# A change to a kernel

A Trainium2 kernel in Tile. Each change is traced through the code before it is run; then its result is given, and at the end why.

## The inputs

From the reference program:

~~~python
D_MODEL = 1024
BATCH = 1
SEQ = 256
DEPTH = 2
GRID_W = 64
CTX_LEN = 256
N_MIXERS = 2
RET_HEADS = 4
RET_QK_DIM = D_MODEL // RET_HEADS
RET_V_DIM = 2 * D_MODEL // RET_HEADS
RET_CHUNK = 128
NAT_HEAD_DIM = 32
NAT_HEADS = D_MODEL // NAT_HEAD_DIM
NAT_WIN_ROWS = 8
NAT_WIN_COLS = 16
MLP_HIDDEN = 4 * D_MODEL
ROPE_BASE = 10000.0
LN_EPS = 1e-5
DN_ALPHA = (2.0 * DEPTH) ** 0.25
DN_BETA = (8.0 * DEPTH) ** -0.25
N_RET_LAYERS = (DEPTH + 1) // 2
N_NAT_LAYERS = DEPTH // 2
kernel_name = 'hybrid_retention_natten_dit'
_drawn_inputs = setup_inputs
def setup_inputs(seed: int = 0) -> dict:
    key = jax.random.key(seed)
    ks = jax.random.split(key, 17)
    f32 = jnp.float32
    def nrm(k, shape, scale):
        return jax.random.normal(k, shape, f32) * scale
    qk_w = RET_HEADS * RET_QK_DIM
    v_w = RET_HEADS * RET_V_DIM
    base_decay = jnp.log(-jnp.log(1.0 - 2.0 ** (-5.0 - jnp.arange(RET_HEADS, dtype=f32))))
    return {
        'x': nrm(ks[0], (BATCH, SEQ, D_MODEL), 1.0),
        'c': nrm(ks[1], (BATCH, D_MODEL), 1.0),
        'ctx': nrm(ks[2], (BATCH, CTX_LEN, D_MODEL), 1.0),
        'c_ctx': nrm(ks[3], (D_MODEL,), 1.0),
        'ada_w': nrm(ks[4], (DEPTH, D_MODEL, 6 * D_MODEL), 0.5 * D_MODEL ** -0.5),
        'ada_b': nrm(ks[5], (DEPTH, 6 * D_MODEL), 0.02),
        'ret_w_in': nrm(ks[6], (N_RET_LAYERS, D_MODEL, 2 * qk_w + 2 * v_w), D_MODEL ** -0.5),
        'ret_w_o': nrm(ks[7], (N_RET_LAYERS, v_w, D_MODEL), DN_BETA * v_w ** -0.5),
        'ret_decay': base_decay + nrm(ks[8], (N_RET_LAYERS, 2, RET_HEADS), 0.1),
        'nat_w_in': nrm(ks[9], (N_NAT_LAYERS, D_MODEL, 3 * D_MODEL), D_MODEL ** -0.5),
        'nat_w_o': nrm(ks[10], (N_NAT_LAYERS, D_MODEL, D_MODEL), DN_BETA * D_MODEL ** -0.5),
        'nat_rpb': nrm(ks[11], (N_NAT_LAYERS, NAT_HEADS, 2 * NAT_WIN_ROWS - 1, 2 * NAT_WIN_COLS - 1), 0.1),
        'mlp_w1': nrm(ks[12], (DEPTH, D_MODEL, MLP_HIDDEN), D_MODEL ** -0.5),
        'mlp_w2': nrm(ks[13], (DEPTH, MLP_HIDDEN, D_MODEL), DN_BETA * MLP_HIDDEN ** -0.5),
        'ln_g': 1.0 + nrm(ks[14], (DEPTH, 2, D_MODEL), 0.02),
        'ln_b': nrm(ks[15], (DEPTH, 2, D_MODEL), 0.02),
    }
def setup_inputs(seed=0):
    import zlib
    import numpy as np
    out = dict(_drawn_inputs(seed))
    spreads = {}
    factors = {'ada_b': 3.274, 'nat_rpb': 64.0}
    for name, (base, spread) in spreads.items():
        noise = np.random.default_rng([zlib.crc32(name.encode()), seed]).standard_normal(out[name].shape)
        drawn = base * np.exp(spread * noise) if base else spread * noise
        out[name] = jnp.asarray(drawn.astype(out[name].dtype))
    for name, factor in factors.items():
        out[name] = (out[name] * factor).astype(out[name].dtype)
    return out
~~~

## The kernel

This version passes the check below. Parts that the changes do not touch are left out, as marked.

~~~python
import math
from contextlib import ExitStack
import numpy as np
import concourse.bass as bass
import concourse.tile as tile
from concourse import mybir
from concourse._compat import with_exitstack
F32 = mybir.dt.float32
F32R = mybir.dt.float32r
AF = mybir.ActivationFunctionType
ALU = mybir.AluOpType
PSUM = bass.MemoryType.PSUM
DRAM = bass.MemoryType.DRAM
P = 128
D = 1024
KC = D // P
NT = 512
NLAT = 256
GRID_W = 64
# ... lines 20 to 49 left out
    row = np.arange(NLAT // GRID_W).astype(f)
    col = np.arange(GRID_W).astype(f)
    inv2 = inv[p % 64]
    for nm, ax in (("row", row), ("col", col)):
# ... lines 54 to 63 left out
        self.tc, self.engine, self.on = tc, engine, on
# ... lines 65 to 94 left out
):
    nc = tc.nc
    pe, act, dve, pool, sp = (
        InOrder(tc, getattr(nc, e), e in PIN)
        for e in ("tensor", "scalar", "vector", "gpsimd", "sync")
    )
    ec = ctx.enter_context
    WB = 5
    cpool = ec(tc.tile_pool(name="cpool", bufs=1))
    rawp = ec(tc.tile_pool(name="rawp", bufs=4))
    hip = ec(tc.tile_pool(name="hip", bufs=WB))
    lop = ec(tc.tile_pool(name="lop", bufs=WB))
    smp = ec(tc.tile_pool(name="smp", bufs=4))
    scp = ec(tc.tile_pool(name="scp", bufs=8))
    arena = ec(tc.tile_pool(name="arena", bufs=1))
    dram = ec(tc.tile_pool(name="dram", bufs=1, space=DRAM))
    psp = ec(tc.tile_pool(name="psp", bufs=8, space=PSUM))
    uid = [0]
    def nm(s):
        uid[0] += 1
        return f"{s}_{uid[0]}"
    def bank(s="ps"):
        return psp.tile([P, 512], F32, tag="ps", name=nm(s))
    def slot(i, shape, dt, s):
        return arena.tile(shape, dt, tag=f"s{i}", name=nm(s))
    def scr(s, dt=F32):
        return scp.tile([P, 512], dt, tag="scr", name=nm(s))
    def tsl(t):
        return slice(t * P, (t + 1) * P)
    def split(raw_ap, hi_ap, lo_ap, eng=None):
        act.copy(out=hi_ap, in_=raw_ap)
        (eng or dve).tensor_sub(out=lo_ap, in0=raw_ap, in1=hi_ap.bitcast(F32))
    def mm3(o, a, b, start, stop):
        (ah, al), (bh, bl) = a, b
        pe.matmul(o, lhsT=ah, rhs=bh, start=start, stop=False)
        pe.matmul(o, lhsT=ah, rhs=bl, start=False, stop=False)
        pe.matmul(o, lhsT=al, rhs=bh, start=False, stop=stop)
# ... lines 132 to 185 left out
    def take(n, ahead=WB):
        first = taken[0]
        while len(units) < min(first + max(n, ahead), len(specs)):
            src, k, ncol = specs[len(units)]
            raw = rawp.tile([P, k, ncol], F32, tag="raw", name=nm("raw"))
            sp.dma_start(out=raw[:], in_=src.rearrange("(k p) n -> p k n", p=P))
            hi = hip.tile([P, k, ncol], F32R, tag="hi", name=nm("hi"))
            lo = lop.tile([P, k, ncol], F32R, tag="lo", name=nm("lo"))
            split(raw[:], hi[:], lo[:])
            units.append((hi, lo))
        taken[0] = first + n
        return units[first : first + n]
    cst = cpool.tile([P, CONSTS.shape[1]], F32, tag="cst", name="cst")
    crow = cpool.tile([96, P], F32, tag="crow", name="crow")
    sp.dma_start(out=crow[0:8, :], in_=c.rearrange("a (k p) -> (a k) p", p=P))
    act.dma_start(out=crow[8:16, :], in_=c_ctx.rearrange("(k p) -> k p", p=P))
    sp.dma_start(out=cst[:], in_=consts)
    act.dma_start(out=crow[16:48, :], in_=ln_g.rearrange("l i (k p) -> (l i k) p", p=P))
    act.dma_start(out=crow[48:80, :], in_=ln_b.rearrange("l i (k p) -> (l i k) p", p=P))
    def cv(name, p0=0, p1=P):
        o, w = CONST_COLS[name]
        return cst[p0:p1, o : o + w]
    ident = cv("ident")
    lnT = cpool.tile([P, 2, 2, 2, KC], F32, tag="lnT", name="lnT")
    cT = cpool.tile([P, KC, 16, 2], F32, tag="cT", name="cT")
    scol = cpool.tile([P, 2, KC], F32, tag="scol", name="scol")
# ... lines 212 to 225 left out
    RR = [cpool.tile([P, 2, D], F32, tag=f"R{t}", name=f"R{t}") for t in range(2)]
    R = [RR[t // 2][:, t % 2, :] for t in range(4)]
# ... lines 228 to 230 left out
    onecol = cpool.tile([P, 33], F32, tag="onecol", name="onecol")
    pool.memset(onecol[:], 0.0)
    pool.memset(onecol[:, 1:2], 1.0)
    mods = {}
    grow = {}
    for l in range(2):
        for w in range(2):
            mods[l, w] = cpool.tile([P, 2, KC, 2], F32, tag=f"mod{l}{w}", name=f"mod{l}{w}")
            grow[l, w] = dram.tile([2, D], F32, tag=f"grow{l}{w}", name=f"grow{l}{w}")
    def ada_load(l, k, offs):
        raw = rawp.tile([P, 2, 512], F32, tag="raw", name=nm("rawa"))
        w_ap = ada_w[l]
        sp.dma_start(
            out=raw[:],
            in_=bass.AP(
                w_ap.tensor,
                w_ap.offset + k * P * 6 * D + offs[0],
                [[6 * D, P], [offs[1] - offs[0], 2], [1, 512]],
            ),
        )
        return raw
    def ada_quarter_load(i, ss):
        raws = []
        for kh in range(2):
            raw = slot(ss[kh], [P, 2, 4, 256], F32, "rawq")
            for s in range(2):
                w_ap = ada_w[0][512 * kh : 512 * kh + 512, s * D + 256 * i : s * D + 256 * i + 256]
                sp.dma_start(out=raw[:, s], in_=w_ap.rearrange("(k p) n -> p k n", p=P))
            raws.append(raw)
        return raws
    def ada_bias(l, offs, nb):
        brow = smp.tile([P, 256], F32, tag="brow", name=nm("brow"), bufs=1)
        ab = ada_b[l]
        for i in range(2):
            sp.dma_start(
                out=brow[64 * i : 64 * i + 64, :nb],
                in_=bass.AP(ab.tensor, ab.offset + offs[i], [[nb, 2], [0, 32], [1, nb]]),
            )
        return brow
    def ada_mm(pr, k, nb, rhs):
        lhsT = cT[:, k, :, :].rearrange("p a t -> p (a t)")
        for j in range(4):
            pe.matmul(
                pr[32 * j : 32 * j + 32, 0:nb],
                lhsT=lhsT,
                rhs=rhs(j),
                start=(k == 0),
# ... lines 278 to 287 stand in the diff
                lhsT=row[:, i * P : (i + 1) * P],
                rhs=cv("sel"),
                start=True,
                stop=True,
            )
        m = mods[l, w]
        for s in range(2):
# ... lines 295 to 300 stand in the diff
            [(0, 0, 2), (0, 1, 0), (0, 1, 1), (0, 1, 2)]
            + [(1, 0, 0), (1, 0, 1), (1, 0, 2), (1, 1, 0), (1, 1, 1), (1, 1, 2)]
# ... lines 303 to 355 stand in the diff
                        )
            yield
    bgs = bg_stream()
    bg_done = [0]
    bg_max = [33]
    def bg(n=1):
        for _ in range(n):
            if bg_done[0] < bg_max[0]:
                bg_done[0] += 1
                next(bgs, None)
    def bg_until(n):
        while bg_done[0] < n:
            bg()
    def load_gate(l, w, nt=2):
        G = cpool.tile([P, 2, D], F32, tag="G", name=nm("G"))
        gt = grow[l, w]
        for t in range(nt):
            act.dma_start(out=G[:, t, :], in_=gt[t : t + 1, :].broadcast_to([P, D]))
        return G
    hTh = cpool.tile([P, KC, NT], F32R, tag="hTh", name="hTh")
    hTl = cpool.tile([P, KC, NT], F32R, tag="hTl", name="hTl")
    def hs(k, a, b):
        return hTh[:, k, a:b], hTl[:, k, a:b]
    def mod_pt(src, half):
        pt = bank("pt")
        for i in range(4):
            pe.transpose(pt[:, tsl(i)], src[:, tsl(4 * half + i)], ident)
        return pt
    def mod_aff(pt, half, t, A, B):
        tmp = scr("aff")
        for i in range(4):
            k = 4 * half + i
            a, b = A[:, k, t // 2 : t // 2 + 1], B[:, k, t // 2 : t // 2 + 1]
            if half == 0:
                dve.tensor_scalar(
                    out=tmp[:, tsl(i)], in0=pt[:, tsl(i)], scalar1=a, scalar2=b, op0=ALU.mult, op1=ALU.add
                )
            else:
                act.activation(out=tmp[:, tsl(i)], in_=pt[:, tsl(i)], func=AF.Identity, scale=a, bias=b)
        return tmp
    def mod_split(tmp, half, t, eng):
        ks = slice(4 * half, 4 * half + 4)
        split(tmp[:].rearrange("p (k t) -> p k t", k=4), hTh[:, ks, tsl(t)], hTl[:, ks, tsl(t)], eng)
    def modulate(src, t, A, B):
        pts = [mod_pt(src, half) for half in range(2)]
        for half in range(2):
            tmp = mod_aff(pts[half], half, t, A, B)
# ... lines 403 to 412 left out
    def ln_tiles(gb, l, i, scaled=True):
        for a in range(2):
            if scaled:
                r = ((a * 2 + l) * 2 + i) * KC
                src = lns[r : r + KC, :].rearrange("(o k) p -> o (k p)", o=1)
            else:
                src = (ln_g, ln_b)[a][l, i : i + 1, :]
# ... lines 420 to 434 left out
    def shift_of(mv, r):
        nmr = smp.tile([P, 1], F32, tag="nmr", name=nm("nmr"))
        dve.tensor_scalar(
            out=nmr[:], in0=mv[:, 0:1], scalar1=r[:], scalar2=-1.0, op0=ALU.mult, op1=ALU.mult
        )
        return nmr
# ... lines 441 to 443 left out
    def center(t, half, mv, r, xn, shift=None):
        sl = slice(half * 512, (half + 1) * 512)
# ... lines 446 to 452 left out
    def residual(t, xn, gb):
        pool.on = True
        pool.tensor_mul(out=R[t], in0=xn, in1=gb[:, 0, :])
        pool.tensor_add(out=R[t], in0=R[t], in1=gb[:, 1, :])
        pool.on = False
    def gated(ps, t, half, G):
        tmp = scr("acc")
        dve.tensor_mul(out=tmp[:], in0=ps[:], in1=G[:, t // 2, half * 512 : (half + 1) * 512])
        return tmp
    def add_to(t, half, tmp, eng):
        sl = slice(half * 512, (half + 1) * 512)
        eng.tensor_add(out=R[t][:, sl], in0=R[t][:, sl], in1=tmp[:])
    def accumulate(ps, t, half, G, fast=False):
        add_to(t, half, gated(ps, t, half, G), dve if fast else pool)
    S_TH, S_TL, S_VH, S_VL, S_GS, S_SH, S_SL, S_T0, S_T1 = range(9)
    pq = [bank("pq") for _ in range(2)]
    pv = [bank("pv") for _ in range(4)]
    AQ = ((S_GS, S_SH), (S_SL, S_VH))
    def quarter_loads(i):
        raws = ada_quarter_load(i, AQ[i % 2])
        for a, src in enumerate((x, ctx_in)):
            cols = slice(256 * i, 256 * i + 256)
            sp.dma_start(out=RR[a][:, :, cols], in_=src[0][:, cols].rearrange("(t p) c -> p t c", p=P))
        return raws
# ... lines 477 to 485 stand in the diff
            out=lgn[:, 0], in_=ret_decay[0].rearrange("(o d) h -> o (d h)", o=1).broadcast_to([P, 8])
        )
        act.activation(out=lgn[:, 0], in_=lgn[:, 0], func=AF.Exp)
        pool.tensor_scalar_mul(out=lgn[:, 0], in0=lgn[:, 0], scalar1=-1.0)
        pool.tensor_scalar_mul(out=lgn[:, 1], in0=lgn[:, 0], scalar1=256.0)
        lgm = cpool.tile([P, 4], F32, tag="lgm", name="lgm")
        pool.tensor_scalar_mul(out=lgm[:], in0=lgn[:, 0, 4:8], scalar1=-1.0)
        dt = slot(S_VL, [P, 5, 384], F32, "dt")
        sp.dma_start(out=dt[:, 0], in_=dist)
        pool.tensor_scalar_max(out=dt[:, 1], in0=dt[:, 0], scalar1=0.0)
        for i, op in ((2, ALU.min), (3, ALU.is_ge), (4, ALU.is_le)):
            pool.tensor_scalar(
                out=dt[:, i], in0=dt[:, 0], scalar1=0.0, scalar2=-1.0 if i == 2 else 1.0 / 16.0,
                op0=op, op1=ALU.mult,
            )
        return lgn, lgm, dt
    def make_strip(h, lgn, lgm, dt):
        e = [scr("e")[:, :384] for _ in range(4)]
        lf, lb = lgn[:, 0, h : h + 1], lgn[:, 0, 4 + h : 5 + h]
        act.activation(out=e[0], in_=dt[:, 1], func=AF.Exp, scale=lf)
        act.activation(out=e[1], in_=dt[:, 2], func=AF.Exp, scale=lb)
        act.activation(out=e[2], in_=dt[:, 0], func=AF.Exp, scale=lf, bias=lgn[:, 1, h : h + 1])
        act.activation(
            out=e[3], in_=dt[:, 0], func=AF.Exp, scale=lgm[:, h : h + 1], bias=lgn[:, 1, 4 + h : 5 + h]
# ... lines 510 to 514 left out
        dve.tensor_scalar_mul(out=strip(h)[:, 0], in0=e[2], scalar1=1.0 / 16.0)
    raws = quarter_loads(0)
    brows = slot(S_T1, [P, 4, P], F32, "brows")
    for j in range(4):
        act.dma_start(
            out=brows[32 * j : 32 * j + 32],
            in_=bass.AP(
                ada_b.tensor,
                ada_b.offset + (j // 2) * D + (j % 2) * P,
                [[0, 32], [256, 4], [1, P]],
            ),
        )
    pr = bank("pada")
# ... lines 528 to 534 stand in the diff
            raws = quarter_loads(i + 1)
        if i == 0:
            tabs = strip_tables()
        m = mods[0, 0]
        for k in (2 * i, 2 * i + 1):
            pt = bank("pt")
            for t in range(4):
                pe.transpose(pt[:, tsl(t)], R[t][:, tsl(k)], ident)
            tmp = scr("aff")
            dve.tensor_scalar(
                out=tmp[:, :NLAT], in0=pt[:, :NLAT], scalar1=m[:, 1, k, 0:1], scalar2=m[:, 0, k, 0:1],
                op0=ALU.mult, op1=ALU.add,
            )
            act.activation(
                out=tmp[:, NLAT:], in_=pt[:, NLAT:], func=AF.Identity, scale=m[:, 1, k, 1:2], bias=m[:, 0, k, 1:2]
            )
            split(tmp[:], hTh[:, k, :], hTl[:, k, :])
        for kk in range(2):
            k = 2 * i + kk
            wh, wl = wq
            for dc in range(2):
                mm3(pq[dc][:], (wh[:, kk, tsl(dc)], wl[:, kk, tsl(dc)]), hs(k, 0, NT), k == 0, k == KC - 1)
            wh, wl = wv
            for t in range(4):
                mm3(pv[t][:], hs(k, t * P, (t + 1) * P), (wh[:, kk, :], wl[:, kk, :]), k == 0, k == KC - 1)
        act.on = dve.on = True
        for h in ((), (0,), (1,), (2, 3))[i]:
            make_strip(h, *tabs)
        act.on = dve.on = False
        if i < 3:
            pr = bank("pada")
            for kh in range(2):
                quarter_ada(pr, raws, kh)
    for a in range(2):
        dve.tensor_scalar_mul(out=RR[a][:], in0=RR[a][:], scalar1=ALPHA)
    pe.on = sp.on = False
    cosr = cv("cosrow").unsqueeze(2).broadcast_to([P, 4, 64])
    cosc = cv("coscol").unsqueeze(1).broadcast_to([P, 4, 64])
    def sin_ap(dc, p0, p1):
        if dc == 0:
            return cv("sinrow", p0, p1).unsqueeze(2).broadcast_to([64, 4, 64])
        return cv("sincol", p0, p1).unsqueeze(1).broadcast_to([64, 4, 64])
    def rotate(pb, th, tl):
        for dc in range(2):
            ps = pb[dc]
            lat = ps[:, :NLAT].rearrange("p (r c) -> p r c", r=4)
            t12 = scr("t12")
            t1 = t12[:, :NLAT].rearrange("p (r c) -> p r c", r=4)
            t2 = t12[:, NLAT:].rearrange("p (r c) -> p r c", r=4)
            act.copy(out=th[:, dc, NLAT:], in_=ps[:, NLAT:])
            dve.tensor_mul(out=t1, in0=lat, in1=cosr if dc == 0 else cosc)
            dve.tensor_mul(out=t2[0:64], in0=lat[64:128], in1=sin_ap(dc, 64, 128))
            dve.tensor_mul(out=t2[64:128], in0=lat[0:64], in1=sin_ap(dc, 0, 64))
# ... lines 588 to 594 stand in the diff
            for dc in range(2):
# ... lines 596 to 602 stand in the diff
            act.copy(out=vh[:, t, :], in_=pv[t][:])
            dve.tensor_sub(out=vl[:, t, :], in0=pv[t][:], in1=vh[:, t, :].bitcast(F32))
    G1 = None
    for h in range(RH):
        last = h == RH - 1
        if h == 0:
            qkh = slot(S_TH, [P, 4, NT], F32R, "qkh")
            qkl = slot(S_TL, [P, 4, NT], F32R, "qkl")
            vh = slot(S_VH, [P, 4, DV], F32R, "vh")
# ... lines 612 to 618 stand in the diff
            proj_T(qkh[:, 0:2], qkl[:, 0:2])
            proj_T(qkh[:, 2:4], qkl[:, 2:4])
            vh = slot(S_VH, [P, 4, DV], F32R, "vh")
            vl = slot(S_VL, [P, 4, DV], F32R, "vl")
            pv = [bank("pv") for _ in range(4)]
            for u in range(4):
                ((wh, wl),) = take(1)
                for t in range(4):
# ... lines 627 to 633 stand in the diff
        gs = slot(S_GS, [P, 4, DV], F32, "gs")
        gu = take(4)
        def gate(t):
            pg = bank("pg")
            for k in range(KC):
                wh, wl = gu[k // 2]
                mm3(pg[:], hs(k, t * P, (t + 1) * P), (wh[:, k % 2, :], wl[:, k % 2, :]), k == 0, k == KC - 1)
                if h == 0 and k == 3:
                    bg()
            return pg
        def masked_scores():
            hi = slot(S_SH, [P, 3 * 512], F32R, "sh")
            lo = slot(S_SL, [P, 3 * 512], F32R, "sl")
            res = []
            o = 0
            for sc in range(4):
                w = NT if sc >= 2 else NLAT
                pS = bank("pS")
                for dc in range(2):
                    mm3(
                        pS[:, :w],
                        (kh[:, dc, tsl(sc)], kl[:, dc, tsl(sc)]),
                        (qh[:, dc, 0:w], ql[:, dc, 0:w]),
                        dc == 0,
                        dc == 1,
                    )
                off = P - (sc % 2) * P
                tmp = scr("sm")
                if sc >= 2:
                    dve.tensor_mul(
                        out=tmp[:].rearrange("p (a t) -> p a t", a=2),
# ... lines 665 to 673 left out
        if h == 0:
            pg = gate(0)
# ... lines 676 to 678 left out
            pg = gate(1)
            act.activation(out=gs[:, 1, :], in_=pg[:], func=AF.Silu)
        else:
            S = masked_scores()
            for t in range(2):
                pg = gate(t)
# ... lines 685 to 687 left out
        for t in range(4):
            po = bank("po")
            scs = list(range(4)) if t < 2 else [2, 3]
            for i, sc in enumerate(scs):
                a, b = S[sc]
                mm3(po[:], (a[:, tsl(t)], b[:, tsl(t)]), (vh[:, sc, :], vl[:, sc, :]), i == 0, i == len(scs) - 1)
            bs = smp.tile([P, 6], F32, tag="st", name=nm("bs"))
            dve.bn_stats(out=bs[:], in_=po[:])
            mv = smp.tile([P, 2], F32, tag="mv", name=nm("mv"))
            dve.bn_aggr(out=mv[:], in_=bs[:])
            r = rstd_of(mv)
            on = scr("on")[:] if t < 2 else gs[:, t, :]
            dve.tensor_scalar(
                out=on, in0=po[:], scalar1=mv[:, 0:1], scalar2=r[:], op0=ALU.subtract, op1=ALU.mult
            )
            if t < 2:
                pool.tensor_mul(out=gs[:, t, :], in0=on, in1=gs[:, t, :])
        oh = slot(S_TH, [P, 4, NT], F32R, "oh")
        ol = slot(S_TL, [P, 4, NT], F32R, "ol")
        def to_oT(t):
            pT = bank("pT")
            for i in range(4):
                pe.transpose(pT[:, tsl(i)], gs[:, t, tsl(i)], ident)
            pv_ = pT[:].rearrange("p (k t) -> p k t", k=4)
            act.copy(out=oh[:, :, tsl(t)], in_=pv_)
            dve.tensor_sub(out=ol[:, :, tsl(t)], in0=pv_, in1=oh[:, :, tsl(t)].bitcast(F32))
        for t in (2, 3):
            pg = gate(t)
            sg = scr("sg")
            act.activation(out=sg[:], in_=pg[:], func=AF.Silu)
            pool.tensor_mul(out=gs[:, t, :], in0=sg[:], in1=gs[:, t, :])
            to_oT(t - 2)
            bg()
        if G1 is None:
            bg_until(9)
            G1 = load_gate(0, 0)
        def tok_mm(t, half, us):
            pw = bank("pw")
            for k in range(4):
                wh, wl = us[k // 2]
                mm3(pw[:], (oh[:, k, tsl(t)], ol[:, k, tsl(t)]), (wh[:, k % 2, :], wl[:, k % 2, :]), k == 0, k == 3)
            return pw
        def tok(t, half, us):
            accumulate(tok_mm(t, half, us), t, half, G1)
        if not last:
            for half in range(2):
                us = take(2)
                for t in range(4):
                    tok(t, half, us)
                    if half == 0 and t < 2:
                        to_oT(t + 2)
                    elif t % 2 == 1:
                        bg()
        else:
            bg_until(33)
            wus = take(4)
            wus = (wus[:2], wus[2:])
            gb = slot(S_VL, [P, 2, D], F32, "gb")
            ln_tiles(gb, 0, 0)
            A, B = fold(0, 0, 0, 1)
            xns = []
            for i in range(2):
                xn2 = slot((S_VH, S_GS)[i], [P, 2, D], F32, "xn")
                xns += [xn2[:, 0, :], xn2[:, 1, :]]
            def proj(t, half):
                return gated(tok_mm(t, half, wus[half]), t, half, G1)
            def white(t, mv, r):
                act.activation(out=xns[t], in_=R[t], func=AF.Identity, scale=r[:], bias=shift_of(mv, r)[:])
# ... lines 756 to 760 left out
            for e in ORDER:
                e.on = True
            add_to(0, 0, proj(0, 0), pool)
            to_oT(2)
            add_to(0, 1, proj(0, 1), dve)
# ... lines 766 to 768 left out
            m0 = moments(0)
            add_to(1, 0, proj(1, 0), pool)
            white(0, *m0)
            tmp = proj(1, 1)
            p0 = turn(0)
# ... lines 774 to 782 left out
            tmp = proj(2, 1)
            p1 = turn(1)
# ... lines 785 to 806 left out
    HS = [S_T0, S_T1, S_SH, S_SL, S_TH, S_TL, S_GS, S_VH]
    LAT, ALL, CTX = slice(0, NLAT), slice(0, NT), slice(NLAT, NT)
    def mm1(us, sl, pb, ks=range(KC)):
        for i in range(2):
            for k in ks:
                wh, wl = us[k // 4]
# ... lines 813 to 816 left out
    G2 = None
    rpb_flat = nat_rpb.rearrange("a h r c -> a (h r c)")
    for hf in range(2):
# ... lines 820 to 825 left out
        if hf == 0:
# ... lines 827 to 832 left out
            mm1(us, LAT, pbs[0], range(4, KC))
# ... lines 834 to 836 left out
            us += take(2, 2)
            mm1(us[2:4], LAT, pbs[1], range(0, 4))
            p3 = turn(3)
            mm1(us[2:4], LAT, pbs[1], range(4, KC))
            f3 = affine(3, p3)
            take(0, 1)
            for half in range(2):
                mod_split(f3[half], half, 3, dve)
            for fp in range(2):
                evac1(pbs[fp], LAT, hts[fp])
            for e in ORDER:
                e.on = False
            for t in range(4):
                residual(t, xns[t], gb)
            for fp in range(2):
                mm1(us[2 * fp : 2 * fp + 2], CTX, pbs[fp])
                evac1(pbs[fp], CTX, hts[fp])
            hid += hts
        bg_max[0] = 73
        for fp in range(len(hid), 8):
            ht = hslot(fp)
            pb = [bank("p1") for _ in range(2)]
            us = take(2)
            mm1(us, ALL, pb)
            dve.on = hf == 0
            evac1(pb, ALL, ht)
            dve.on = False
            hid.append(ht)
            if hf:
                bg(2)
            if hf == 0 and fp < 6:
                ps_ = slice(16 * (fp - 2), 16 * (fp - 1))
                sp.dma_start(out=rpb_copies[ps_, :], in_=rpb_flat.broadcast_to([16, NRPB]))
        if G2 is None:
            G2 = load_gate(0, 1)
        for half in range(2):
            last = hf == 1 and half == 1
            pb = [bank("p2") for _ in range(4)]
            def mm2(t, u, un):
                wh, wl = un
                for kk in range(2):
                    k = 2 * u + kk
                    ht = hid[u]
                    mm3(
                        pb[t][:], (ht[:, kk, 0, tsl(t)], ht[:, kk, 1, tsl(t)]), (wh[:, kk, :], wl[:, kk, :]),
                        k == 0, k == 15,
                    )
            nheld = 4 if last else 0
            for u in range(8 - nheld):
                (un,) = take(1)
                for t in range(4):
                    mm2(t, u, un)
                bg()
            if not last:
                for t in range(4):
                    accumulate(pb[t], t, half, G2)
                continue
            bg_until(73)
            bg_max[0] = 200
            held = take(4)
            gb = slot(S_VL, [P, 2, D], F32, "gb")
            ln_tiles(gb, 0, 1)
            A, B = fold(0, 1, 1, 0)
            xns = []
            for t in range(4):
                if t % 2 == 0:
                    xn2 = slot(HS[t // 2], [P, 2, D], F32, "xn")
                xns.append(xn2[:, t % 2, :])
                for i in range(4):
# ... lines 906 to 914 stand in the diff
    wm = cv("wmask").unsqueeze(1).broadcast_to([P, 12, 64])
    qds = [dram.tile([4, 2, HD, NLAT], F32, tag=f"qd{g}", name=f"qd{g}") for g in range(8)]
    kds = [dram.tile([4, 2, HD, NT], F32, tag=f"kd{g}", name=f"kd{g}") for g in range(8)]
    N_Q, N_K0, N_K1, N_V, N_B, N_P0, N_P1 = S_GS, S_SH, S_SL, S_TH, S_TL, S_VH, S_T1
    N_OH, N_OL = S_T0, S_VL
    q3 = {}
    k3 = {}
    nq = [0]
    nus = {}
    def project(kind, g):
        w, ds = (NLAT, qds) if kind == "q" else (NT, kds)
        if g % 2 == 0:
            nus[kind] = take(2)
        us = nus[kind]
        i = g % 2
        pb = bank("pn")
        for k in range(KC):
            wh, wl = us[k // 4]
            mm3(pb[:, :w], (wh[:, k % 4, tsl(i)], wl[:, k % 4, tsl(i)]), hs(k, 0, w), k == 0, k == KC - 1)
        hi, lo = scr("nhi", F32R), scr("nlo", F32R)
# ... lines 935 to 937 left out
        else:
            tmp = scr("qs")
            dve.tensor_scalar_mul(out=tmp[:, :w], in0=pb[:, :w], scalar1=QS)
            split(tmp[:, :w], hi[:, :w], lo[:, :w])
        for a, src in enumerate((hi, lo)):
# ... lines 943 to 961 left out
    def project_v(half, t):
        if t == 0:
            vu[0] = take(4)
        ps = bank("pnv")
        for k in range(KC):
            wh, wl = vu[0][k // 2]
            mm3(ps[:], hs(k, t * P, (t + 1) * P), (wh[:, k % 2, :], wl[:, k % 2, :]), k == 0, k == KC - 1)
        act.copy(out=vtile(t, half), in_=ps[:])
    def load_bias(hp):
# ... lines 971 to 974 left out
        for r in range(2):
            for i in range(2):
                src = bass.AP(
# ... lines 978 to 993 left out
    def scores(g, jp):
        if jp == 0:
            sums[g] = (
                smp.tile([P, 2, 4], F32, tag="mn", name=nm("mn"), bufs=2),
                smp.tile([P, 2, 4], F32, tag="sums", name=nm("sums"), bufs=2),
# ... lines 999 to 1001 left out
        for j, qt, ps in todo:
            pe.matmul(ps[:], lhsT=q3[g][:, j, tsl(qt)], rhs=k3[g][:, j, :], start=True, stop=True)
        for j, qt, ps in todo:
            s = scr("s")
            dve.tensor_tensor_reduce(
# ... lines 1007 to 1009 left out
                scale=1.0,
# ... lines 1011 to 1073 left out
    G1 = load_gate(1, 0, 1)
# ... lines 1075 to 1092 left out
        wh, wl = un
        oTh, oTl = oTs[0]
        for kk in range(2):
# ... lines 1096 to 1137 left out
    xn2 = slot(N_K0, [P, 2, D], F32, "xn")
    gb = slot(N_K1, [P, 2, D], F32, "gb")
    ln_tiles(gb, 1, 0)
    A, B = fold(1, 0, 1, 1)
# ... lines 1142 to 1147 left out
        e.on = True
# ... lines 1149 to 1159 left out
    shift = shift_of(mv0, r0)
# ... lines 1161 to 1170 left out
    shift = shift_of(mv1, r1)
# ... lines 1172 to 1177 left out
        e.on = False
    for t in range(2):
        residual(t, xn2[:, t, :], gb)
    G2 = load_gate(1, 1, 1)
# ... lines 1182 to 1184 left out
    for kh in range(2):
        for f2 in range(2):
            mm1(us4[2 * f2 : 2 * f2 + 2], LAT, pbs[f2], range(4 * kh, 4 * kh + 4))
    for f4 in range(8):
        ht = slot(HS1[f4], [P, 4, 2, NLAT], F32R, "hid1")
        for f2 in range(2):
            if f4 == 0:
                pb = pbs[f2]
            else:
                us = take(2)
                pb = [bank("p1") for _ in range(2)]
# ... lines 1196 to 1202 left out
    def mm2b(t, half, u, un, only=None):
        wh, wl = un
        for i, (ps, cols) in enumerate(parts[t, half]):
# ... lines 1206 to 1223 left out
    held = take(4)
    for e in (pe, act, dve, pool):
        e.on = True
    st1 = scr("st1")[:, :24].rearrange("p (q s) -> p q s", q=4)
    def quarter(q):
        return slice(256 * q, 256 * q + 256)
    gq = {}
    def gate_quarter(q):
        ps = parts[1, q // 2][(q // 2) * (q % 2)][0][:, quarter(q % 2)]
        gq[q] = scr("acc")
        dve.tensor_mul(out=gq[q][:, :256], in0=ps, in1=G2[:, 0, quarter(q)])
    def add_quarter(q):
        dve.tensor_add(out=R[1][:, quarter(q)], in0=R[1][:, quarter(q)], in1=gq[q][:, :256])
    def stat_quarter(q):
        dve.bn_stats(out=st1[:, q, :], in_=R[1][:, quarter(q)])
    def store(t, sl):
        sp.dma_start(out=out[0, tsl(t), sl], in_=xn2[:, t, sl])
    def last_norm(t, a, sl, mv, r):
        xn = xn2[:, t, sl]
        dve.scalar_tensor_tensor(
            out=xn,
            in0=xn if a else R[t][:, sl],
            scalar=r[:] if a else mv[:, 0:1],
            in1=gb[:, a, sl],
            op0=ALU.mult if a else ALU.subtract,
            op1=ALU.add if a else ALU.mult,
        )
        if a:
            store(t, sl)
    def gain_offset(t, sl):
        xn = xn2[:, t, sl]
        pool.tensor_mul(out=xn, in0=xn, in1=gb[:, 0, sl])
        pool.tensor_add(out=xn, in0=xn, in1=gb[:, 1, sl])
        store(t, sl)
    for half in range(2):
        for u in range(14, 16):
            mm2b(0, half, u, held[2 * (u - 14) + half])
# ... lines 1261 to 1280 stand in the diff
    m1 = moments(1)
    last_norm(0, 1, quarter(0), *m0)
    gain_offset(0, quarter(1))
    for a in range(2):
        for half in range(2):
            last_norm(1, a, slice(512 * half, 512 * half + 512), *m1)
_INS = [
    "x", "c", "ctx", "c_ctx", "ada_w", "ada_b", "ret_w_in", "ret_w_o", "ret_decay",
    "nat_w_in", "nat_w_o", "nat_rpb", "mlp_w1", "mlp_w2", "ln_g", "ln_b",
]
_OUTS = [((1, 256, 1024), "float32")]
def kernel(**inputs):
# ... lines 1293 to 1301 left out
    for name, a in named:
        arrays[f"in_{name}_dram"] = a
        args.append(nc.dram_tensor(f"in_{name}_dram", a.shape, _mybir.dt.from_np(a.dtype), kind="ExternalInput").ap())
    for i, (shape, dtype) in enumerate(_OUTS):
        dt = _mybir.dt.from_np(_np.dtype(dtype))
        args.append(nc.dram_tensor(f"out_{i}_dram", shape, dt, kind="ExternalOutput").ap())
# ... lines 1308 to 1311 left out
~~~

## The check

Each version is built for the chip and then run in the instruction-level simulator with its race detector on. The run must end, and the outputs must be finite and agree with the reference within bounds. A version can fail by a data race, a semaphore race, a deadlock, NaN or inf, wrong values, a read of memory that it has not written, or a refusal by the build. The simulator fills memory that was never written with NaN and refuses most reads of bytes that still belong to an earlier tile. Tile gives a tile its slot at its first write; tiles of one tag take their slots in the order in which the code first writes them, while other ready work may be reordered; a deadlock over slots is found when the kernel is built. The race detector takes semaphore waits and drains, with what follows from them, as order. Queue order serves between TensorE's matmuls and transposes, except in the row-tile case below; on another engine it does not order a compute instruction's write after an earlier compute instruction's read, whatever the distance. It also counts as data races, when nothing orders them, two engines on one PSUM bank and 32-partition quadrant, reads included; two matmuls from different row tiles of one tiling mode into one bank and quadrant; and two Pool instructions in which different Q7 cores both read or both write the same 16 partitions, the cores being counted from each operand's start partition. A wait on an engine's compute instruction covers its earlier compute instructions. Most reads of SBUF or PSUM bytes last written under another tensor's name are refused, padding included.

## Change 1, to the kernel above

~~~diff
--- before.py
+++ after.py
@@ -278,10 +278,13 @@
                 stop=(k == KC - 1),
                 tile_position=(0, 32 * j),
             )
-    def ada_columns(l, w, pr, brow, nb, c0):
+    def ada_row(pr, brow, nb, p0=0, p1=P, row=None):
+        if row is None:
+            row = smp.tile([P, 256], F32, tag="row", name=nm("row"), bufs=1)
+        dve.tensor_add(out=row[p0:p1, :nb], in0=pr[p0:p1, 0:nb], in1=brow[p0:p1, :nb])
+        return row
+    def ada_columns(l, w, pr, row, nb, c0):
         ni = nb // P
-        row = smp.tile([P, 256], F32, tag="row", name=nm("row"), bufs=1)
-        dve.tensor_add(out=row[:, :nb], in0=pr[:, 0:nb], in1=brow[:, :nb])
         for i in range(ni):
             pe.matmul(
                 pr[:, 256 + 8 * i : 264 + 8 * i],
@@ -295,6 +298,32 @@
             src = pr[:, 256 : 256 + 8 * ni].rearrange("p (i s j t) -> p s j i t", i=ni, s=2, j=2)[:, s]
             dst = m[:, s, c0 : c0 + 2 * ni, :].rearrange("p (j i) t -> p j i t", i=ni)
             dve.tensor_scalar_add(out=dst, in0=src, scalar1=float(s))
+    def on_pe(l, w, part):
+        return (l, w, part) in ((0, 0, 2), (1, 1, 2))
+    def bg_load(l, w, part, offs, n):
+        if l == 1 or w == 0:
+            return ada_load(l, n, offs)
+        raw = rawp.tile([P, 2, 512], F32, tag="raw", name=nm("rawa"))
+        w_ap = ada_w[l][256 * (n % 4) : 256 * (n % 4) + 256, offs[n // 4] : offs[n // 4] + 512]
+        sp.dma_start(out=raw[:], in_=w_ap.rearrange("(k p) n -> p k n", p=P))
+        return raw
+    def weigh(acc, raw, t, k, first):
+        col = scol[:, t, k : k + 1]
+        if first:
+            dve.tensor_scalar_mul(out=acc, in0=raw, scalar1=col)
+        else:
+            dve.scalar_tensor_tensor(out=acc, in0=raw, scalar=col, in1=acc, op0=ALU.mult, op1=ALU.add)
+    def fold_rows(pr, js, nt, src):
+        for t in range(nt):
+            for i, j in enumerate(js):
+                pe.matmul(
+                    pr[32 * j : 32 * j + 32, 0:256],
+                    lhsT=onecol[:, 1 - t : 33 - t],
+                    rhs=src(t)[:, i * 256 : (i + 1) * 256],
+                    start=(t == 0),
+                    stop=(t == nt - 1),
+                    tile_position=(0, 32 * j),
+                )
     def bg_stream():
         plan = []
         for l, w, part in (
@@ -303,53 +332,49 @@
         ):
             sh, sc, g = 3 * w * D, (3 * w + 1) * D, (3 * w + 2) * D
             offs = (sh + 512 * part, sc + 512 * part) if part < 2 else (g, g + 512)
-            for k in range(KC):
-                plan.append((l, w, part, offs, k))
-        nxt = ada_load(plan[0][0], plan[0][4], plan[0][3])
+            for n in range(KC):
+                plan.append((l, w, part, offs, n))
+        nxt = bg_load(*plan[0])
         yield
-        for n, (l, w, part, offs, k) in enumerate(plan):
+        for step, (l, w, part, offs, n) in enumerate(plan):
             raw = nxt
-            if n + 1 < len(plan):
-                nl, _, _, noffs, nk = plan[n + 1]
-                nxt = ada_load(nl, nk, noffs)
-            if l == 1 and (w, part) != (1, 2):
-                if k == 0:
+            if step + 1 < len(plan):
+                nxt = bg_load(*plan[step + 1])
+            nt = 2 if l == 0 or (w == 0 and part < 2) else 1
+            if n == 0:
+                brow = ada_bias(l, offs, 256)
+                row = None
+            if on_pe(l, w, part):
+                if n == 0:
+                    pr = bank("pada")
+                ada_mm(pr, n, 256, lambda j: raw[:, j // 2, (j % 2) * 256 : (j % 2 + 1) * 256])
+                if n == KC - 1:
+                    row = ada_row(pr, brow, 256)
+            elif l == 0:
+                for kk in range(2):
+                    for t in range(nt):
+                        weigh(spare(t), raw[:, kk, :], t, 2 * (n % 4) + kk, n % 4 == 0 and kk == 0)
+                if n % 4 == 3:
+                    yield
+                    s = n // 4
+                    pr = bank("pada")
+                    fold_rows(pr, (2 * s, 2 * s + 1), nt, spare)
+                    row = ada_row(pr, brow, 256, 64 * s, 64 * s + 64, row)
+            else:
+                if n == 0:
                     acc = slot(S_VL, [P, 2, D], F32, "acc")
-                flat = raw[:].rearrange("p a n -> p (a n)")
-                for t in range(2):
-                    if k == 0:
-                        dve.on = (l, w, part) == (1, 0, 0)
-                        dve.tensor_scalar_mul(out=acc[:, t], in0=flat, scalar1=scol[:, t, k : k + 1])
-                        dve.on = False
-                    else:
-                        dve.scalar_tensor_tensor(
-                            out=acc[:, t], in0=flat, scalar=scol[:, t, k : k + 1], in1=acc[:, t],
-                            op0=ALU.mult, op1=ALU.add,
-                        )
-                if k == KC - 1:
-                    brow = ada_bias(l, offs, 256)
+                for t in range(nt):
+                    dve.on = n == 0 and (w, part) == (0, 0)
+                    weigh(acc[:, t], raw[:].rearrange("p a n -> p (a n)"), t, n, n == 0)
+                    dve.on = False
+                if n == KC - 1:
                     pr = bank("pada")
-                    for t in range(2):
-                        for j in range(4):
-                            pe.matmul(
-                                pr[32 * j : 32 * j + 32, 0:256],
-                                lhsT=onecol[:, 1 - t : 33 - t],
-                                rhs=acc[:, t, j * 256 : (j + 1) * 256],
-                                start=(t == 0),
-                                stop=(t == 1),
-                                tile_position=(0, 32 * j),
-                            )
-            else:
-                if k == 0:
-                    brow = ada_bias(l, offs, 256)
-                    pr = bank("pada")
-                ada_mm(pr, k, 256, lambda j: raw[:, j // 2, (j % 2) * 256 : (j % 2 + 1) * 256])
-            if k == KC - 1:
+                    fold_rows(pr, range(4), nt, lambda t: acc[:, t])
+                    row = ada_row(pr, brow, 256)
+            if n == KC - 1:
                 if part < 2:
-                    ada_columns(l, w, pr, brow, 256, 4 * part)
+                    ada_columns(l, w, pr, row, 256, 4 * part)
                 else:
-                    row = smp.tile([P, 256], F32, tag="row", name=nm("row"), bufs=1)
-                    dve.tensor_add(out=row[:], in0=pr[:, 0:256], in1=brow[:])
                     for t in range(2 - l):
                         sp.dma_start(
                             out=grow[l, w][t].rearrange("(j c) -> j c", j=4), in_=row[t:P:32, :]
@@ -477,9 +502,11 @@
     def quarter_ada(pr, raws, kh):
         for k in range(4 * kh, 4 * kh + 4):
             ada_mm(pr, k, P, lambda j: raws[kh][:, j // 2, k - 4 * kh, (j % 2) * P : (j % 2 + 1) * P])
-    strips = [slot(S_T0 + i, [P, 2, 2, 384], F32, "strips") for i in range(2)]
+    strips = [slot(S_T0 + i, [P, 2048], F32, "strips") for i in range(2)]
     def strip(h):
-        return strips[h // 2][:, h % 2]
+        return strips[h // 2][:, (h % 2) * 768 : (h % 2 + 1) * 768].rearrange("p (a u) -> p a u", a=2)
+    def spare(t):
+        return strips[t][:, 1536:2048]
     def strip_tables():
         lgn = cpool.tile([P, 2, 8], F32, tag="lgn", name="lgn")
         sp.dma_start(
@@ -528,7 +555,7 @@
     for kh in range(2):
         quarter_ada(pr, raws, kh)
     for i in range(4):
-        ada_columns(0, 0, pr, brows[:, i], P, 2 * i)
+        ada_columns(0, 0, pr, ada_row(pr, brows[:, i], P), P, 2 * i)
         wq = take(1, 2)[0]
         wv = take(1, 1 if i < 3 else WB)[0]
         if i < 3:
@@ -588,7 +615,7 @@
             dve.tensor_sub(out=tl[:, dc, NLAT:], in0=ps[:, NLAT:], in1=th[:, dc, NLAT:].bitcast(F32))
             dve.tensor_add(out=t12[:, :NLAT], in0=t12[:, :NLAT], in1=t12[:, NLAT:])
             split(t12[:, :NLAT], th[:, dc, :NLAT], tl[:, dc, :NLAT])
-    def proj_T(th, tl):
+    def proj_T(th, tl, first=False):
         pb = [bank("pq") for _ in range(2)]
         for u in range(2):
             ((wh, wl),) = take(1)
@@ -596,7 +623,8 @@
                 for kk in range(4):
                     k = 4 * u + kk
                     mm3(pb[dc][:], (wh[:, kk, tsl(dc)], wl[:, kk, tsl(dc)]), hs(k, 0, NT), k == 0, k == KC - 1)
-            bg()
+            if first:
+                bg()
         rotate(pb, th, tl)
     def evac_v(pv, vh, vl):
         for t in range(4):
@@ -612,7 +640,7 @@
             vl = slot(S_VL, [P, 4, DV], F32R, "vl")
             rotate(pq, qkh[:, 0:2], qkl[:, 0:2])
             evac_v(pv, vh, vl)
-            proj_T(qkh[:, 2:4], qkl[:, 2:4])
+            proj_T(qkh[:, 2:4], qkl[:, 2:4], True)
         else:
             qkh = slot(S_TH, [P, 4, NT], F32R, "qkh")
             qkl = slot(S_TL, [P, 4, NT], F32R, "qkl")
@@ -627,7 +655,7 @@
                     for kk in range(2):
                         k = 2 * u + kk
                         mm3(pv[t][:], hs(k, t * P, (t + 1) * P), (wh[:, kk, :], wl[:, kk, :]), k == 0, k == KC - 1)
-                if u % 2:
+                if u:
                     bg()
             evac_v(pv, vh, vl)
         qh, ql, kh, kl = qkh[:, 0:2], qkl[:, 0:2], qkh[:, 2:4], qkl[:, 2:4]
@@ -906,9 +934,12 @@
                     mm2(t, 4 + i, held[i])
                     if i == 1 and t >= 2:
                         modulate(xns[t - 2], t - 2, A, B)
+                dve.on = True
+                tmp = gated(pb[t], t, 1, G2)
                 stat(t, 0)
-                accumulate(pb[t], t, 1, G2, fast=True)
+                add_to(t, 1, tmp, dve)
                 stat(t, 1)
+                dve.on = False
                 normalize(t, xns[t])
     QS = -float(HD) ** -0.5
     ZO = 2 * 384
@@ -1261,20 +1292,21 @@
         add_to(0, half, gated(parts[0, half][0][0], 0, half, G2), dve)
         stat(0, half)
     m0 = moments(0)
-    last_norm(0, 0, quarter(0), *m0)
-    shift = shift_of(*m0)
-    for sl in (slice(512, D), quarter(1)):
-        act.activation(out=xn2[:, 0, sl], in_=R[0][:, sl], func=AF.Identity, scale=m0[1][:], bias=shift[:])
-    gain_offset(0, slice(512, D))
     for u in range(14, 16):
         mm2b(1, 0, u, held[2 * (u - 14)])
     for i in range(2):
         for u in range(14, 16):
             mm2b(1, 1, u, held[2 * (u - 14) + 1], i)
+    last_norm(0, 0, quarter(0), *m0)
+    for q in range(2):
+        gate_quarter(q)
+    shift = shift_of(*m0)
+    for sl in (slice(512, D), quarter(1)):
+        act.activation(out=xn2[:, 0, sl], in_=R[0][:, sl], func=AF.Identity, scale=m0[1][:], bias=shift[:])
+    gain_offset(0, slice(512, D))
     for f, q in (
-        (gate_quarter, 0), (gate_quarter, 1), (add_quarter, 0), (add_quarter, 1), (stat_quarter, 0),
-        (stat_quarter, 1), (gate_quarter, 2), (add_quarter, 2), (gate_quarter, 3), (stat_quarter, 2),
-        (add_quarter, 3), (stat_quarter, 3),
+        (add_quarter, 0), (add_quarter, 1), (stat_quarter, 0), (stat_quarter, 1), (gate_quarter, 2),
+        (add_quarter, 2), (gate_quarter, 3), (stat_quarter, 2), (add_quarter, 3), (stat_quarter, 3),
     ):
         f(q)
     stats[1] = st1
~~~

### Trace

1. The hunks in order.
- `ada_columns` loses its `row` add, which moves to `ada_row` (tag `row`, bufs 1).
- New helpers: `on_pe`, `bg_load`, `weigh`, `fold_rows`.
- `bg_stream` is rewritten. Layer 0's w=1 parts are weighed on the vector engine into `spare(t)`, and a second `yield` appears inside the body.
- `strips` grows from 1536 to 2048 floats in tags s7 and s8. `spare(t)` is columns 1536:2048.
- The quarter loop calls `ada_row` first.
- `proj_T` calls `bg()` only with `first`, and the V loop calls it for u=1,2,3.
- The end of layer 0's MLP splits `accumulate` under `dve.on`.
- The final norm is reordered.

2. Sizes and operands. `[P, 2048]` F32 is 8 KiB per partition. `xn` and `gb` are also 2*1024 floats, and `HS` places `hid` tiles and `xn` in S_T0 and S_T1, so little or nothing is added. `strip(h)` takes 768 columns, viewed as 2 x 384; h odd ends at 1536. `spare` starts at 1536, so there is no overlap. In `weigh`, `scol[:, t, k:k+1]` is a [P, 1] scalar, legal for the vector engine, and every operand starts at partition 0. These close.

3. First write of `strips[1]`. `brows` also sits in S_T1 and is written by DMA before the loop. `strips[1]` is first written by `make_strip(2)` at i=3, after `ada_row(pr, brows[:, 3], P)` in the code. The first `bg()` comes later, in `proj_T(..., True)`, so `spare(1)` does not come ahead of `brows`. Clean.

4. `bg_load` for l=0, w=1. n=0..3 load rows 256*(n%4) onward with columns from offs[0]; n=4..7 do so from offs[1]. `raw[:, kk]` holds rows of chunk 2*(n%4)+kk, matching the scalar's k. `fold_rows(pr, (2s, 2s+1), nt, spare)` reads source columns i*256 for i=0,1 and writes partitions 64s to 64s+63. `ada_row` adds exactly those partitions. For s=0 the `row` tile is created, and for s=1 it is reused. `onecol[:, 1-t : 33-t]` puts the one at column t. The arithmetic is right. `start` for t=0 in each j covers that j's own quadrant. At s=1 a new bank is taken, and `ada_columns` then uses that bank's columns 256 on, while `row` has all 128 partitions. Good.

5. How many steps does the stream take now? Before, there was one initial yield plus eight per part: 9 after (0,0,2), then 17, 25, 33. Those are the constants `bg_until(9)`, `bg_max = [33]` and `bg_until(33)`. Now a part with l=0 that is not on PE yields at each n, and again inside `if n % 4 == 3`, so it takes 8+2=10.
- (0,0,2) ends at 9.
- (0,1,0) ends at 19.
- (0,1,1) ends at 29.
- (0,1,2) ends at 39.

The layer 1 parts then end at 47, 55, 63, 71, 79, and 87 for (1,1,2).

6. State at 33. Calls 30, 31 and 32 do n=0,1,2 of (0,1,2). Call 33 does n=3: it weighs, then stops at the inner yield. The fold of s=0, all of n=4..7, the fold of s=1 and the DMA into `grow[0,1]` are not yet emitted. `bg()` refuses to pass `bg_max[0] = 33`, and no unseen `bg_until` could exceed that without looping. `fold(0, 0, 0, 1)` needs only parts 0 and 1, done at 29, so it is unharmed.

7. What follows the 33rd step? `bg_max[0] = 73` is set inside the hf loop, after the first four `hid` pieces. In hf=0 the fp loop calls no `bg` (`if hf: bg(2)`). Then comes `G2 = load_gate(0, 1)`, which reads `grow[0, 1]`. Its write belongs to step 39, later in the code, so the gate read precedes every write of that DRAM tile.

8. The spare columns. `strips[0]` and `strips[1]` must live until step 39. `HS` begins with S_T0 and S_T1. The body of `hslot` is left out; with `HS` as its list, `hid[0]` takes S_T0 and is written by `evac1` before the MLP's second product. Its slot comes free only when all accessors of `strips[0]` are done, among them `fold_rows` of step 34 and the `weigh` calls of 35 to 38.

9. Can the scheduler pull those later steps forward? Step 34 takes `pr = bank("pada")`, tag `ps`. In code order it follows the first `bg()` of the u loop, thus after the four `pb` banks of `p2` have been written by `mm2(t, 0, un)`. Tiles of one tag are first written in code order, so `pada` cannot be written before the `p2` banks. `mm2(t, 0, ...)` reads `hid[0]`. The circle: `hid[0]` waits for the release of `strips[0]`; that waits for the fold of step 34; that waits for the first writes of the `p2` banks; and those wait for `hid[0]`. Reordering of ready work cannot break it.

10. Is it worse or better for layer 1? `bg_until(73)` now stops in (1,1,1) after n=0,1 (71+2). Its `acc` is in S_VL with six steps to go, and `gb = slot(S_VL, ...)` follows in the code. A second slot conflict of the same kind, met later.

11. The MLP tail hunk: `gated` reads `pb[t]`, then `stat(t, 0)` reads the half already accumulated, then `add_to`, then `stat(t, 1)`. The values agree with the old order. `nt=1` for layer 1's gate and its w=1 parts leaves t=1 columns at the bias alone, and those serve only context tokens, which layer 1's second half does not use (`LAT`). Fine.

12. Final norm: `gate_quarter(0)` and `(1)` move ahead of the activations and read `parts[1, 0]`, finished by the preceding `mm2b(1, 0, u, ...)`. `last_norm(0, 0, quarter(0))` still precedes `last_norm(0, 1, ...)`. Nothing new is left unordered by Tile.

13. Weighing. The two inner yields per part shift every milestone, while 33 and 73 stay. Faults follow, among them a gate read before its write, and a slot cycle over `strips` against `hid[0]`. The slot cycle is met while the kernel is built, before any simulated read, so a deadlock is forecast. The remaining doubt is that the builder might first report the gate's unwritten tile.

Verdict before the run: it deadlocks (chance of passing: 4 in 100).

### Result

The version deadlocked.

~~~text
DeadlockException: Deadlock detected!
Tile brow_761_4768 (needed by I-4769, InstDMACopy from kernel.py::68) is waiting for a slot of tag 'brow' of pool 'smp' (bufs=1); all of that tag's slots are held by brow_457_2809.
Tile hid_624_3739 (needed by I-3909, InstTensorCopy from kernel.py::68) is waiting for a slot of tag 's7' of pool 'arena' (bufs=1); all of that tag's slots are held by strips_9_125.
Tile hi_673_4141 (needed by I-4143, InstTensorCopy from kernel.py::68) is waiting for a slot of tag 'hi' of pool 'hip' (bufs=5); all of that tag's slots are held by hi_570_3485, hi_610_3688, hi_627_3767, hi_635_3824, hi_665_4073.
Tile p1_681_4211 (needed by I-4225, InstMatmult from kernel.py::68) is waiting for a slot of tag 'ps' of pool 'psp' (bufs=8); all of that tag's slots are held by p1_620_3735, p1_621_3736, p1_622_3737, p1_623_3738, p1_653_4051, p1_654_4052, p1_670_4137, p1_671_4138.
Tile raw_686_4219 (needed by I-4220, InstDMACopy from kernel.py::68) is waiting for a slot of tag 'raw' of pool 'rawp' (bufs=4); all of that tag's slots are held by raw_672_4139, raw_675_4145, raw_683_4213, rawa_511_3138.
If the tiles on a line above must be live at the same time, raise bufs= for their tag or give some of them another tag.
  line 1340, in kernel: with _tile.TileContext(nc) as tc:
~~~

## Trying a fix

Steps 8, 9 and 13 found it: `hid_624_3739` is `hid[0]`, tag `s7` is S_T0, `strips_9_125` its holder, and `brow_457_2809` belongs to the unfinished (0,1,2). Dropping the inner `yield` restores the marks 33 and 73 together, and any later one in left-out lines.

~~~diff
--- before.py
+++ after.py
@@ -356,5 +356,4 @@
                         weigh(spare(t), raw[:, kk, :], t, 2 * (n % 4) + kk, n % 4 == 0 and kk == 0)
                 if n % 4 == 3:
-                    yield
                     s = n // 4
                     pr = bank("pada")
~~~

Each part again takes eight steps, so (0,1,2) ends at 33, with its folds and gate write emitted before `hid[0]` and `load_gate(0, 1)`. (1,1,1) ends at 73, before `gb` wants S_VL. Weighing and folding now share a step: each `pada` bank waits for its own `weigh` calls, whose inputs come earlier in the code, so no new circle is seen. The reordered tails remain untested and could hide a second fault. Chance of passing: 87 in 100.

The patched version passed the check.

The run confirms that without the inner `yield` the slots suffice; the patched version was not run on a chip. The patch cures the fault and gives up the pause between weighing and folding. Limits of 39 and 79 were another place to mend, and any later limit in left-out lines might have to move too. "each `pada` bank waits for its own `weigh` calls" is false for (0,0,2) and (1,1,2), which use `ada_mm`. `hid[0]` rests on the left-out `hslot`. The reordered tails were not tested alone.

## Why change 1 failed

The deciding rule is that a slot is freed only after all of its tile's accesses, while tiles of one tag are first written in code order. The check states the order of first writes, and the message shows the holders that were not released. The kernel before the change had eight yields per part, so its limits fell on part ends, and it did not use the strips as accumulators.

On a chip. The build stops while the instructions are being ordered, so no program exists and nothing reaches a chip.

The trace in hindsight. Steps 5 to 9 decided it, and the recount 9, 19, 29, 39 holds. Step 7 is false in "after the first four `hid` pieces": `for fp in range(2)` gives two. Step 13 is false in "shift every milestone": the first, 9, is unmoved. Step 11 is false for (1,1,2): `on_pe` sends that part to `ada_mm`, which ignores `nt` and computes t=1 too; this changes nothing in the verdict. Step 8 rested on the left-out `hslot`; the message confirms tag `s7`. Step 9's cycle through the `p2` banks is sound, but the message shows it closing earlier, on the p1 banks. The message names neither the gate read of step 7 nor the `S_VL` conflict of step 10. The patched version has neither: (0,1,2) ends at 33 before `G2`, and (1,1,1) at 73 before `gb`.

To carry over. When a background generator gains or loses a yield, recount the step at which each part ends and compare it with every cap and `until` constant. A part left half done keeps the slot of every tile that its remaining steps still read or write, here `brow` and `raw` as well as the strips.
